# A change to a kernel

A Trainium2 kernel in raw Bass. Each change is traced through the code before it is run; then its result is given, and at the end why.

## The inputs

From the reference program:

~~~python
D_MODEL = 1024
BATCH = 1
SEQ = 256
DEPTH = 2
DEC_BATCH = 8
DEC_SEQ = 1
PAST_LEN = 2048
PAGE_SIZE = 128
S5_WIDTH = D_MODEL // 2
S5_GROUP = 16
S5_GROUPS = S5_WIDTH // S5_GROUP
S5_STATE = 64
GDN_HEAD_DIM = 128
GDN_WIDTH = D_MODEL // 2
GDN_HEADS = GDN_WIDTH // GDN_HEAD_DIM
GDN_CONV = 4
GDN_CHUNK = 64
QKV_WIDTH = 3 * GDN_WIDTH
D_FF = (7 * D_MODEL) // 2
N_EXPERTS = 8
TOP_K = 2
N_DENSE = (DEPTH + 1) // 2
N_MOE = DEPTH // 2
N_MOD = 6
NORM_EPS = 1e-6
L2_EPS = 1e-6
IN_SIZES = (S5_WIDTH, QKV_WIDTH, GDN_WIDTH, GDN_HEADS, GDN_HEADS, D_MODEL, D_MODEL)
IN_COLS = S5_WIDTH + QKV_WIDTH + GDN_WIDTH + 2 * GDN_HEADS + 2 * D_MODEL
kernel_name = 'hybrid_s5_gdn_adaln_moe_step'
~~~

The reference program's inputs, by name, type and shape:

~~~text
x_prompt: float32 [1, 256, 1024]
x_sample: float32 [8, 1, 1024]
c_prompt: float32 [1, 1024]
c_sample: float32 [8, 1024]
state_s5_re: float32 [2, 8, 32, 64]
state_s5_im: float32 [2, 8, 32, 64]
state_gdn: float32 [2, 8, 4, 128, 128]
state_conv: float32 [2, 8, 3, 1536]
g_mix: float32 [2, 1024]
g_ffn: float32 [2, 1024]
g_final: float32 [1024]
w_ada: float32 [2, 1024, 6144]
b_ada: float32 [2, 6144]
w_in: float32 [2, 1024, 4616]
s5_lambda_re: float32 [2, 32, 64]
s5_lambda_im: float32 [2, 32, 64]
s5_log_dt: float32 [2, 32]
s5_b_re: float32 [2, 32, 64, 16]
s5_b_im: float32 [2, 32, 64, 16]
s5_c_re: float32 [2, 32, 16, 64]
s5_c_im: float32 [2, 32, 16, 64]
s5_d: float32 [2, 512]
w_s5_glu: float32 [2, 512, 2048]
gdn_conv_w: float32 [2, 4, 1536]
gdn_a_log: float32 [2, 4]
gdn_dt_bias: float32 [2, 4]
gdn_norm_w: float32 [2, 128]
w_gdn_out: float32 [2, 512, 1024]
w_out: float32 [2, 1024, 1024]
w_ffn_gate_up: float32 [1, 1024, 7168]
w_ffn_down: float32 [1, 3584, 1024]
w_router: float32 [1, 1024, 8]
b_router: float32 [1, 8]
w_exp_gate_up: float32 [1, 8, 1024, 7168]
w_exp_down: float32 [1, 8, 3584, 1024]
~~~

## The kernel

This version passes the check below. Parts that the changes do not touch are left out, as marked.

~~~python
import math
from contextlib import ExitStack
import numpy as np
import concourse.bass as bass
from concourse import mybir
ALU = mybir.AluOpType
ACT = mybir.ActivationFunctionType
AX = mybir.AxisListType
F32 = mybir.dt.float32
F32R = mybir.dt.float32r
I32 = mybir.dt.int32
P = 128
D = 1024
SEQ = 256
NB = 8
N = SEQ + NB
KD = D // P
DEPTH = 2
S5W = D // 2
G5, C5, ST = 32, 16, 64
UT = S5W // P
# ... lines 22 to 24 left out
QT = 3 * NH
# ... lines 26 to 28 left out
FF = 7 * D // 2
FT = FF // P
NE = 8
CAP = 128
PASSES = -(-N // CAP)
EPS = 1e-6
SLOT = 8
RING = 7
SPL = 4
ADA_T = 6 * D // P
# ... lines 39 to 42 left out
UP_S, DOWN_S = 2 * FT * KD // SLOT, FT * KD // SLOT
FFN_S = UP_S + DOWN_S
# ... lines 45 to 47 left out
CH = 512
NCH = FF // CH
COLS = {}
_at = 0
for _n, _w in (("g_mix", KD), ("g_ffn", KD), ("b_ada", ADA_T), ("s5_d", UT), ("conv_w", TAPS * QT), ("gdn_w", 1),
               ("lam_re", JT), ("lam_im", JT), ("log_dt", JT), ("a_log", NH), ("dt_bias", NH), ("g_final", KD),
               ("b_router", NE)):
# ... lines 55 to 59 left out
def trunk_program(nc, x_in, c_in, cols_in, masks_in, iota_in, sel_in, bpk_in, cpk_in, s5s_in, gdn_in, conv_in,
                  wab_in, wr_in, w_in, y_out, s5_out, gdnp_out, gdns_out, conv_out):
    with ExitStack() as ctx:
        def sb(name, shape, dt=F32):
            return ctx.enter_context(nc.sbuf_tensor(name, shape, dt))
        sems = {}
        def sem(name):
            if name not in sems:
                sems[name] = ctx.enter_context(nc.semaphore(name))
            return sems[name]
        xT = sb("xT", [P, KD, N])
        hT = sb("hT", [P, KD, N])
        slab = sb("slab", [P, QT * (3 + N) + QT * N])
        raw = slab[:, 0:QT * (3 + N)].rearrange("p (a b) -> p a b", b=3 + N)
        cv = slab[:, QT * (3 + N):].rearrange("p (a b) -> p a b", b=N)
        arena = sb("arena", [P, 2 * FT * N])
        ring = sb("ring", [P, RING, SLOT * P])
        bpk = sb("bpk", [P, UT, 2, P])
        cpk = sb("cpk", [P, JT, 2, 32])
        ckk = sb("ckk", [P, JT, 2, 32])
        cols = sb("cols", [P, DEPTH, NCOL])
        masks = sb("masks", [P, len(MASKS), P])
        selw = sb("selw", [P, NE, NE])
        ones = sb("ones", [P, P])
        cT = sb("cT", [P, KD, 32])
        mods = sb("mods", [P, DEPTH, ADA_T, 1 + NB])
        whi = sb("whi", [P, SPL, SLOT * P], F32R)
        wlo = sb("wlo", [P, SPL, SLOT * P], F32R)
        s5s = sb("s5s", [P, DEPTH, JT, 2, NB])
        conv0 = sb("conv0", [P, DEPTH, QT, NB, 3])
        wab = sb("wab", [P, DEPTH, KD, 2 * NH])
        wr = sb("wr", [P, KD, NE])
        s5o = sb("s5o", [P, JT, 2, 1 + NB])
        cvo = sb("cvo", [P, QT, 1 + NB, 3])
        rstd = sb("rstd", [P, N])
        tmp = sb("tmp", [P, 2, N])
        ssb = tmp[:, 1, :]
        sm = sb("sm", [P, 19, JT])
        pw = sb("pw", [P, 7, JT])
        smi = sb("smi", [P, JT], I32)
        sx = sb("sx", [P, 4, JT * NB])
        gd = sb("gd", [P, 12, 3 * NH])
        dg = sb("dg", [NB, 2, NH, NB])
        rowb = sb("rowb", [P, 2, NH * NB])
        ktk = sb("ktk", [NH * NB, P])
# ... lines 105 to 111 stand in the diff
        arena_at, slab_at = where(arena), where(slab)
        def over(name, shape, base, at, dt=F32R):
            return nc.alloc_sbuf_tensor_at(name, shape, dt, offset=base + 4 * at)
        gates, adas = over("gates", [P, 2 * KD, N], where(whi), 0, F32), over("adas", [P, 512], where(whi), 2 * KD * N, F32)
        behind = 2 * KD * N + 512
        uT, zs = over("uT", [P, UT, N], where(whi), behind, F32), over("zs", [P, NH, N], where(whi), behind + UT * N, F32)
        ident, upper, strict, blk, blkT = (masks[:, i, :] for i in range(5))
        def ar(at, *shape):
            n = int(np.prod(shape))
            v = arena[:, at:at + n]
            if len(shape) == 2:
                return v.rearrange("p (a b) -> p a b", b=shape[1])
            if len(shape) == 3:
                return v.rearrange("p (a b c) -> p a b c", b=shape[1], c=shape[2])
            return v
        B1 = 1024
        cosT = ar(0, JT, HALF)
        sinT = ar(2 * B1, JT, 2, HALF)
        st = ar(6 * B1, 8, 2, SEQ)
        wrot = ar(10 * B1, 2, SEQ)
        rrot = [ar(10 * B1 + 512, 2, SEQ), ar(11 * B1, 2, SEQ)]
        prot = ar(11 * B1 + 512, 2, SEQ)
        sq = ar(6 * B1, KD, N)
        xsq = cv[:, 0:KD, :]
        nrm = ar(0, KD, N)
        onrm = hT[:, 0:NH, :]
        mats = {}
        for i, names in enumerate(("decT vn", "dec y", "ln vb", "lnT", "att", "e", "eT", "p", "pT", "kbg nwT", "kg", "qg")):
            for n in names.split():
                mats[n] = [ar(i * B1 + c * 512, NH, P) for c in range(NC)]
        s_pr = ar(5 * B1, NH, P)
        s0 = ar(5 * B1, NH * NB, P)
        vm = ar(0, NH * NB, P)
        oT = raw[:, 0:NH, 3:3 + N]
        osq = hT[:, NH:2 * NH, :]
# ... lines 147 to 164 stand in the diff
        full = [sem(f"full{b}") for b in range(8)]
        free = [sem(f"free{b}") for b in range(8)]
        group, order, reads = {}, [], [0] * 8
        ROT = 7
        def open_bank(pe, name, readers=1):
            b = len(order) % ROT
            if reads[b]:
                pe.wait_ge(free[b], reads[b])
            reads[b] += readers
            group[name] = (b, len(order) // ROT + 1, reads[b])
            order.append(name)
            return bank[b]
        def filled(eng, name):
            b, n, _ = group[name]
            eng.wait_ge(full[b], n)
# ... lines 180 to 185 stand in the diff
        landed = [sem(f"landed{r}") for r in range(RING)]
        used = sem("slots_used")
# ... lines 188 to 209 left out
        def then(eng, ins, name):
            count[name] = count.get(name, 0) + 1
            ins.then_inc(sem(name), 1)
            eng.wait_ge(sem(name), count[name])
        def takes(eng, ins, name):
            gives(ins, name)
            b, _, n = group[name]
            eng.wait_ge(free[b], n)
        LOADS = ("x", "c", "cols", "masks", "iota", "sel", "s5s", "conv0", "wab", "wr")
# ... lines 219 to 221 left out
        block = ctx.enter_context(nc.Block())
        TURN = 4
# ... lines 224 to 242 stand in the diff
            return [c for c in range(NCH) if m == KD * (c + 1) + SPL - 1]
        def turned_after(m):
# ... lines 245 to 256 left out
        def _(pe):
            def rms(tag):
                ps = open_bank(pe, ("rms",) + tag)
# ... lines 260 to 264 left out
                ins.then_inc(full[group[("rms",) + tag][0]], 1)
            def close(ins, name):
                ins.then_inc(full[group[name][0]], 1)
            def project(name, rhs, kt, readers=1):
                ps = open_bank(pe, name, readers)
# ... lines 270 to 272 left out
            def tok_logits(name, w):
                ps = open_bank(pe, name)
                for g in range(3):
                    m = P if g < 2 else NB
                    for k in range(KD):
                        ins = pe.matmul(ps[0:m, 8 * g:8 * g + 8], hT[:, k, P * g:P * g + m], w[:, k, :],
                                        start=k == 0, stop=k == KD - 1)
                close(ins, name)
            def bu(l, j):
                ps = open_bank(pe, ("bu", l, j))
                a = 32 * (j % 4)
                for c in range(2):
                    ins = pe.matmul(ps[:, c * SEQ:(c + 1) * SEQ], bpk[a:a + 32, j // 4, c, :],
                                    uT[a:a + 32, j // 4, 0:SEQ], start=True, stop=True)
                close(ins, ("bu", l, j))
            def batch4(name, fn, readers=1):
                ps = open_bank(pe, name, readers)
# ... lines 290 to 295 left out
            def ada_slots(n):
                for _ in range(n):
# ... lines 298 to 301 left out
                    for jj in range(2):
                        j = 2 * (at % 2) + jj
                        w = [weights(pe) for _ in range(4)][0]
                        i = (stream.pos if stream.blk else stream.pos - 1) % RING
                        ins = pe.matmul(bank[7][32 * j:32 * j + 32, :], cT[:, at // 2, :],
# ... lines 307 to 315 left out
            def ada_turn(l, rd):
                pe.wait_ge(sem("ada_copied"), rounds["n"])
                name = ("adt", l, rd)
                ps = open_bank(pe, name)
# ... lines 320 to 500 left out
            def gdn_samples(l, fill):
# ... lines 502 to 504 left out
                ps = open_bank(pe, name)
# ... lines 506 to 508 left out
                ps = open_bank(pe, name)
# ... lines 510 to 512 left out
                ps = open_bank(pe, name)
# ... lines 514 to 517 left out
                ps = open_bank(pe, name)
# ... lines 519 to 526 left out
                ps = open_bank(pe, name)
# ... lines 528 to 530 left out
                for i in range(NB):
                    name = ("so", l, i)
                    ps = open_bank(pe, name)
                    close(pe.matmul(ps[:, :], ktk[:, :], vm[0:hb, 4 * i:4 * i + 4, :].rearrange("p a b -> p (a b)"),
                                    start=True, stop=True), name)
            def drained():
                for b in range(8):
                    if reads[b]:
                        pe.wait_ge(free[b], reads[b])
            def split_product(o, part, xh, xl, first, last, begins):
                wh, wl = part(whi), part(wlo)
                for n, (w, x) in enumerate(((wh, xh), (wl, xh), (wh, xl))):
# ... lines 543 to 546 left out
            def dense():
                drained()
                BODY = 4 * RING
                with pe.Fori(0, UP_S // BODY) as it:
                    for s in range(BODY):
                        f, half = s // 2, s % 2
                        pe.wait_ge(sem("lo_done"), it * BODY + (s + 1))
                        if half == 0:
                            pe.wait_ge(sem("act_done"), it * (BODY // 2) + f if f >= 2 else it * (BODY // 2 - 1 + f) + 1)
                        for k in range(KD):
                            if s == 0 and k % 4 == 0:
                                pe.wait_ge(sem("hl_done"), k // 4 + 1)
                            ins = split_product(bank[2 * (f % 2) + half][:, 0:N],
                                                lambda t: t[:, s % SPL, k * P:(k + 1) * P], hh[:, k, :], hl[:, k, :],
                                                k == 0, k == KD - 1, k == 0)
                        if half:
                            ins.then_inc(sem("up_full"), 1)
                for m in range(KD):
                    if m >= 2:
                        pe.wait_ge(sem("down_taken"), m - 1)
                    for k in range(FT):
                        b = m * FT + k
                        s, i = UP_S + b // SLOT, b % SLOT
# ... lines 570 to 573 left out
                        ins = split_product(bank[4 + m % 2][:, 0:N], lambda t: t[:, s % SPL, i * P:(i + 1) * P],
# ... lines 575 to 578 left out
            def experts_setup():
                pe.wait_ge(ld["wr"], 16)
                pe.wait_ge(sem("h_act"), 4 * KD)
                pe.wait_ge(sem("h_smp"), 4)
                tok_logits(("rl",), wr)
                for g in range(3):
# ... lines 585 to 591 stand in the diff
                pe.wait_ge(sem("sel_done"), 1)
                ps = open_bank(pe, ("rank",))
                for g in range(4):
# ... lines 595 to 598 left out
                        ins = pe.matmul(o, ones[0:ka, 0:m], rt[0:ka, a, :], start=a == 0, stop=g == 3 and a == 2)
                    if g < 3:
                        ins = pe.matmul(o, upper[0:m, 0:m], rt[0:m, g, :], start=g == 0, stop=True)
# ... lines 602 to 633 stand in the diff
                        pe.wait_ge(sem("dcT_done"), q * 1 + 1)
                    if c >= 2:
                        pe.wait_ge(sem("turned_done"), q * NCH + (c - 1))
                    for t in range(CH // P):
                        ins = pe.transpose(bank[4 + c % 2][:, CAP * t:CAP * t + CAP], erow[0:CAP, c % 2, t * P:(t + 1) * P],
                                           ident[0:CAP, 0:CAP])
                    ins.then_inc(sem("turned_full"), 1)
                for s in range(UP_S):
# ... lines 642 to 644 left out
                        pe.wait_ge(sem("act_done"), q * NCH + (FT + 1 + c - 1))
                    w = [t[:, s % SPL, :] for t in (whi, wlo)]
# ... lines 647 to 653 stand in the diff
                    if k == KD - 1:
                        ins.then_inc(sem("up_full"), 1)
                    if k == TURN and c:
                        turn(c - 1)
                    if s in COMBINE:
# ... lines 659 to 664 stand in the diff
                            ins = pe.transpose(bank[4][0:CAP, P * t:P * t + m], dw[0:m, t, :], ident[0:m, 0:m])
                        ins.then_inc(sem("dcT_full"), 1)
                for s in range(DOWN_S):
                    m = UP_S + s
                    pe.wait_ge(sem("lo_done"), q * FFN_S + (base + m + 1))
                    if s % (CH // P) == 0:
                        pe.wait_ge(sem("turned_done"), q * NCH + (s // (CH // P) + 1))
                    w = [t[:, m % SPL, :] for t in (whi, wlo)]
                    for n, (x, part) in enumerate(((eh, 0), (eh, 1), (el, 0))):
                        for half in range(2):
                            ins = pe.matmul(bank[6 + half][0:CAP, :], x[:, s, :], w[part][:, CH * half:CH * half + CH],
                                            start=s == 0 and n == 0, stop=s == FT - 1 and n == 2)
                            if n == 0 and half == 0:
                                ins.then_inc(sem("spl_used"), 1)
                            if s == FT - 1 and n == 2:
# ... lines 680 to 688 stand in the diff
            mixer(1)
            rms(("ffn", 1))
            experts_setup()
            rounds_of(pe, Experts())
            for k in range(KD):
                pe.wait_ge(sem("sq_done"), KD * (count_rms(("end", 0)) - 1) + k + 1)
                ins = pe.matmul(bank[0][:, 0:N], ones[:, :], xsq[:, k, :], start=k == 0, stop=k == KD - 1)
            ins.then_inc(sem("end_full"), 1)
        @block.sync
        def _(sp):
            def segment(n0, n1, before, gone, each):
                def load(n, at=None):
                    sp.dma_start(ring[:, n % RING, :], w_in[n if at is None else at]).then_inc(landed[n % RING], 16)
# ... lines 702 to 705 left out
                with sp.Fori(0, whole) as i:
# ... lines 707 to 732 left out
            with sp.Fori(1, NE) as e:
# ... lines 734 to 736 left out
            with sp.If(most > CAP):
                with sp.Fori(1, PASSES) as a:
                    with sp.Fori(0, NE) as e:
                        expert_weights(a * NE + e, e, 0, FFN_S)
            sp.wait_ge(sem("y_done"), KD)
            sp.dma_start(y_out, hT[:, :, :]).then_inc(sem("y_out"), 16)
            sp.wait_ge(sem("y_out"), 16)
        @block.scalar
        def _(act):
# ... lines 746 to 751 left out
            act.dma_start(bpk[:, :, :, :], bpk_in[0]).then_inc(sem("b_in"), 16)
# ... lines 753 to 768 left out
            def shift(l, at, n):
                for k in range(KD):
                    act.wait_ge(sem("h_scaled"), KD * n + k + 1)
                    act.activation(hT[:, k, 0:SEQ], hT[:, k, 0:SEQ], ACT.Identity,
                                   bias=mods[:, l, at + k, 0:1]).then_inc(sem("h_act"), 1)
            def ada_copy(n):
# ... lines 775 to 777 left out
                act.activation(adas[:, :], bank[7][:, :], ACT.Copy).then_inc(sem("ada_copied"), 1)
# ... lines 779 to 789 left out
            def mixer(l):
# ... lines 791 to 848 left out
                for s in range(3):
                    if s:
                        fill(4 + 2 * s)
                    for c in range(NC):
                        for n in ("e", "eT"):
# ... lines 854 to 856 left out
                            gives(act.activation(mats[n][c], ps[:, :].rearrange("p (h t) -> p h t", h=NH), ACT.Copy), name)
                    fill(5 + 2 * s)
                for s in range(3):
                    fill(10 + 2 * s)
                    for c in range(NC):
                        name = ("yl", l, s, c)
                        ps = filled(act, name)
                        gives(act.activation(mats["y"][c], ps[:, :].rearrange("p (h t) -> p h t", h=NH), ACT.Copy), name)
                    fill(11 + 2 * s)
                fill(16)
                for c in range(NC):
                    name = ("wt", l, c)
                    ps = filled(act, name)
                    gives(act.activation(mats["nwT"][c], ps[:, :].rearrange("p (h t) -> p h t", h=NH), ACT.Copy,
                                         scale=-1.0), name)
                fill(17)
                for c in range(NC):
                    name = ("vn", l, c)
                    ps = filled(act, name)
                    gives(act.activation(mats["vn"][c], ps[:, :].rearrange("p (h t) -> p h t", h=NH), ACT.Copy), name)
# ... lines 877 to 879 left out
                    gives(act.activation(oT[:, :, P * c:P * c + P], ps[:, :].rearrange("p (h t) -> p h t", h=NH),
                                         ACT.Copy), name)
# ... lines 882 to 893 left out
            def high(r, land, m, count):
                act.wait_ge(landed[r], land)
                act.wait_ge(sem("spl_used"), count)
                act.activation(whi[:, m % SPL, :], ring[:, r, :], ACT.Copy).then_inc(sem("hi_done"), 1)
            squares("x_mix")
            act.wait_ge(sem("gs_out"), 16)
            for s in range(LAG):
# ... lines 901 to 905 left out
            for half in range(2):
                i = slice(4 * half, 4 * half + 4)
                act.wait_ge(sem("h_act"), KD + 4 * (half + 1))
                act.activation(hh[:, i, :], hT[:, i, :], ACT.Copy).then_inc(sem("hh_done"), 1)
            filled(act, ("y", 0, UT - 1))
            act.dma_start(bpk[:, :, :, :], bpk_in[1]).then_inc(sem("b_in"), 16)
            act.dma_start(cpk[:, :, :, :], cpk_in[1]).then_inc(sem("c5_in"), 16)
            BODY = 4 * RING
            def dense_tile(it, f):
                act.wait_ge(sem("up_full"), it * (BODY // 2) + (f + 1))
                act.wait_ge(sem("act_done"), it * (BODY // 2) + (f + 1))
                act.activation(sg[:, f % 2, :], bank[2 * (f % 2)][:, 0:N], ACT.Silu).then_inc(sem("silu_done"), 1)
                act.wait_ge(sem("act_done"), it * (BODY // 2) + (f + 2))
                act.activation(ahi[:, bass.ds(it * (BODY // 2) + f, 1), :], sg[:, f % 2:f % 2 + 1, :],
                               ACT.Copy).then_inc(sem("ah_done"), 1)
            with act.Fori(0, UP_S // BODY) as it:
                for s in range(BODY):
                    n = MIX0_END + s + LAG
                    high(n % RING, it * (16 * BODY // RING) + 16 * (n // RING + 1), s + LAG, it * BODY + (s + LAG + 1))
# ... lines 925 to 927 left out
            for s in range(UP_S + LAG, FFN_S):
# ... lines 929 to 931 left out
            squares("x_mix", KD)
            act.wait_ge(sem("gs_out"), 32)
# ... lines 934 to 966 stand in the diff
                    for c in silu_after(m):
                        act.wait_ge(sem("up_full"), q * NCH + (FT + c + 1))
                        act.wait_ge(sem("act_done"), q * NCH + (FT + 1 + c - 1))
                        act.activation(srow[0:CAP, c % 2, :], bank[2 * (c % 2)][0:CAP, :],
                                       ACT.Silu).then_inc(sem("silu_done"), 1)
                    for c in turned_after(m):
                        act.wait_ge(sem("turned_full"), q * NCH + (c + 1))
                        act.activation(eh[:, 4 * c:4 * c + 4, :],
                                       bank[4 + c % 2][:, 0:4 * CAP].rearrange("p (a b) -> p a b", b=CAP),
                                       ACT.Copy).then_inc(sem("eh_done"), 1)
                    if m == COMBINE[0]:
                        self.rows(g)
# ... lines 979 to 986 stand in the diff
        @block.vector
        def _(v):
            def d(ins):
                then(v, ins, "v")
# ... lines 991 to 995 left out
            def norm(l, which, g, at):
# ... lines 997 to 1003 left out
                takes(v, mean_root(ps, n, D), name)
# ... lines 1005 to 1007 left out
                hs = hT[:, :, SEQ:N]
# ... lines 1009 to 1011 left out
                for k in range(KD):
                    v.scalar_tensor_tensor(hT[:, k, 0:SEQ], xT[:, k, 0:SEQ], mod[:, at + 8 + k, 0:1], rstd[:, 0:SEQ],
# ... lines 1014 to 1018 left out
            def ts(o, a, s1, s2, op0, op1=ALU.bypass):
                if s2 is None:
# ... lines 1021 to 1075 left out
            def s5_gain(l):
# ... lines 1077 to 1094 left out
                W = [P, JT, 32]
# ... lines 1096 to 1106 left out
            def s5_samples(l):
# ... lines 1108 to 1111 left out
                W = [P, JT, NB]
# ... lines 1113 to 1176 left out
            def conv_samples(l):
                W = [P, QT, NB]
# ... lines 1179 to 1184 left out
                for t in range(1, TAPS):
                    src = conv0[:, l, :, :, t] if t < 3 else raw[:, :, 3 + SEQ:3 + N]
# ... lines 1187 to 1317 left out
            def gdn_samples(l, fill):
                hb = NH * NB
                W = [NB, NH, NB]
# ... lines 1321 to 1353 left out
                for i in range(NB):
                    name = ("so", l, i)
                    ps = filled(v, name)[:, :].rearrange("p (a b) -> p a b", b=P)
                    gives(v.tensor_tensor(s0[:, 4 * i:4 * i + 4, :], s0[:, 4 * i:4 * i + 4, :], ps, ALU.add), name)
# ... lines 1358 to 1378 left out
            def mixer(l):
# ... lines 1380 to 1394 left out
                for j in range(S5_STEPS):
# ... lines 1396 to 1400 left out
                    if j - 1 in ends:
                        ada_mod(*ADA_IN[l][ends.index(j - 1)])
                    if j in Y_AFTER:
                        s5_output(l, Y_AFTER.index(j))
# ... lines 1405 to 1418 left out
                for m in range(KD):
                    name = ("go", l, m)
                    takes(v, v.tensor_tensor(hT[:, m, :], gates[:, KD + m, :], filled(v, name)[:, 0:N], ALU.mult), name)
                    v.tensor_tensor(hT[:, m, :], hT[:, m, :], gates[:, m, :], ALU.add).then_inc(sem("merged"), 1)
                residual(lambda m: (filled(v, ("wo", l, m)), lambda ins: gives(ins, ("wo", l, m))), 16, "x_mix", mods[:, l])
            def residual(src, at, done, mod, tiles=range(KD)):
                for m in tiles:
                    ps, mark = src(m)
# ... lines 1427 to 1433 left out
            def s5_output(l, i):
                name = ("y", l, i)
                ps = filled(v, name)[:, 0:N]
                gives(v.scalar_tensor_tensor(uT[:, i, :], uT[:, i, :], col(l, "s5_d", i, 1), ps, ALU.mult, ALU.add), name)
                taken(v, name)
                v.tensor_copy(ini[:, 3:4], uT[:, i, 0:1]).then_inc(sem("y_sum"), 1)
            def route():
                lg = rtx[:, 0:3, :]
                d(v.memset(rtx[:, :, :], 0.0))
# ... lines 1443 to 1448 stand in the diff
                tt(lg[:, 0:2], ps[:, 0:2], bc(br[:, None, :], [P, 2, NE]), ALU.add)
                takes(v, v.tensor_tensor(lg[0:NB, 2:3], ps[0:NB, 2:3], bc(br[0:NB, None, :], [NB, 1, NE]), ALU.add), name)
                v.wait_ge(ld["sel"], 16)
                W = [P, 3, NE, NE]
                before, same = ar(at_e, 3, NE, NE), ar(at_e + CH, 3, NE, NE)
                mine, other = bc(lg[:, :, :, None], W), bc(lg[:, :, None, :], W)
                tt(before, other, mine, ALU.is_gt)
                tt(same, other, mine, ALU.is_equal)
                tt(same, same, bc(selw[:, None, :, :], W), ALU.mult)
                tt(before, before, same, ALU.add)
                d(v.tensor_reduce(rtx[:, 3:6, :], before, AX.X, ALU.add))
                d(v.tensor_scalar(rt[:, :, :], rtx[:, 3:6, :], 2.0, None, ALU.is_lt))
# ... lines 1461 to 1466 stand in the diff
                d(v.tensor_reduce(rtx[:, 9, 0:3], cw, AX.X, ALU.add))
                d(v.reciprocal(rtx[:, 9, 0:3], rtx[:, 9, 0:3]))
                tt(cw, cw, bc(rtx[:, 9, 0:3, None], [P, 3, NE]), ALU.mult)
                name = ("rank",)
                ps = filled(v, name)[:, 0:32].rearrange("p (g e) -> p g e", e=NE)
# ... lines 1472 to 1477 left out
                d(v.tensor_copy(pick[:, 0, :, 0:NE], pos))
                v.tensor_copy(pick[:, 1, :, 0:NE], cw).then_inc(sem("cnt_done"), 1)
# ... lines 1480 to 1516 stand in the diff
                        v.wait_ge(sem("silu_done"), q * NCH + (FT + c + 1))
                        v.tensor_tensor(erow[0:CAP, c % 2, :], srow[0:CAP, c % 2, :], bank[2 * (c % 2) + 1][0:CAP, :],
                                        ALU.mult).then_inc(sem("act_done"), 1)
                    for c in turned_after(m):
                        v.wait_ge(sem("eh_done"), q * NCH + (c + 1))
                        i = slice(4 * c, 4 * c + 4)
                        v.tensor_tensor(el[:, i, :], four(bank[4 + c % 2]), eh[:, i, :].bitcast(F32),
                                        ALU.subtract).then_inc(sem("turned_done"), 1)
                    if m - LAG in COMBINE:
# ... lines 1526 to 1534 stand in the diff
            norm(0, "ffn", "g_ffn", 24)
            v.tensor_copy(ini[:, 3:4], rstd[:, 0:1]).then_inc(sem("act_done"), 1)
            def low(m, count):
                v.wait_ge(sem("hi_done"), count)
                v.tensor_tensor(wlo[:, m % SPL, :], ring[:, (low.base + m) % RING, :], whi[:, m % SPL, :].bitcast(F32),
                                ALU.subtract).then_inc(sem("lo_done"), 1)
            low.base = MIX0_END
            low(0, 1)
            for half in range(2):
                v.wait_ge(sem("hh_done"), half + 1)
                i = slice(4 * half, 4 * half + 4)
                v.tensor_tensor(hl[:, i, :], hT[:, i, :], hh[:, i, :].bitcast(F32),
                                ALU.subtract).then_inc(sem("hl_done"), 1)
            for s in range(1, LAG):
                low(s, s + 1)
            BODY = 4 * RING
            def dense_tile(it, f):
                v.wait_ge(sem("silu_done"), it * (BODY // 2) + (f + 1))
                v.tensor_tensor(sg[:, f % 2, :], sg[:, f % 2, :], bank[2 * (f % 2) + 1][:, 0:N],
                                ALU.mult).then_inc(sem("act_done"), 1)
                v.wait_ge(sem("ah_done"), it * (BODY // 2) + (f + 1))
                i = bass.ds(it * (BODY // 2) + f, 1)
                v.tensor_tensor(alo[:, i, :], sg[:, f % 2:f % 2 + 1, :], ahi[:, i, :].bitcast(F32),
                                ALU.subtract).then_inc(sem("al_done"), 1)
            with v.Fori(0, UP_S // BODY) as it:
                for s in range(BODY):
                    low(s + LAG, it * BODY + (s + LAG + 1))
# ... lines 1562 to 1564 left out
            def down(m):
                v.wait_ge(sem("down_full"), m + 1)
                return bank[4 + m % 2], lambda ins: ins.then_inc(sem("down_taken"), 1)
            done = 0
            for s in range(UP_S + LAG, FFN_S):
                low(s, s + 1)
                if s == UP_S + 6:
                    s5_decay(1)
                if s == UP_S + 13:
                    s5_rotation(1)
                if s == UP_S + 20:
                    s5_gain(1)
                while done < KD and (FT * (done + 1) - 1) // SLOT + SPL <= s - UP_S:
# ... lines 1578 to 1589 left out
            d(mean_root(bank[0], 4, D))
# ... lines 1591 to 1593 left out
            for k in range(KD):
                v.scalar_tensor_tensor(hT[:, k, :], xT[:, k, :], col(0, "g_final", k, 1), rstd[:, :],
                                       ALU.mult, ALU.mult).then_inc(sem("y_done"), 1)
        @block.gpsimd
        def _(pool):
# ... lines 1599 to 1601 left out
            def tables(l):
# ... lines 1603 to 1609 left out
                while n < HALF:
                    W = [P, JT, n]
# ... lines 1612 to 1616 left out
                    p(pool.tensor_tensor(co, co, x, ALU.subtract))
# ... lines 1618 to 1676 left out
def _const():
# ... lines 1678 to 1686 left out
    iota = np.broadcast_to(np.arange(PASSES * CAP, dtype=np.float32), (P, PASSES * CAP)).copy()
    sel = np.broadcast_to((np.arange(NE)[None, :] < np.arange(NE)[:, None]).astype(np.float32), (P, NE, NE)).copy()
    return masks, iota, sel
def layouts(i):
# ... lines 1691 to 1693 left out
    masks, iota, sel = _const()
# ... lines 1695 to 1706 left out
    bpk = np.zeros((DEPTH, UT, 4, 2, C5, 2, 2, ST), np.float32)
    cpk = np.zeros((DEPTH, 2, ST, JT, 2, 2, C5), np.float32)
    for part, (bn, cn) in enumerate((("s5_b_re", "s5_c_re"), ("s5_b_im", "s5_c_im"))):
# ... lines 1710 to 1714 left out
    bpk = bpk.reshape(DEPTH, UT, P, 2, P).transpose(0, 2, 1, 3, 4)
# ... lines 1716 to 1767 left out
~~~

## The check

Each version is built for the chip and then run in the instruction-level simulator with its race detector on. The run must end, and the outputs must be finite and agree with the reference within bounds. A version can fail by a data race, a semaphore race, a deadlock, NaN or inf, wrong values, a read of memory that it has not written, or a refusal by the build. The simulator fills memory that was never written with NaN and refuses most reads of bytes that still belong to an earlier tile.

## Change 1, to the kernel above

~~~diff
--- before.py
+++ after.py
@@ -105,7 +105,7 @@
         ini = sb("ini", [P, 4])
         rt = sb("rt", [P, 3, NE])
         rtx = sb("rtx", [P, 12, NE])
-        pick = sb("pick", [P, 2, 3, NE + 1])
+        pick = sb("pick", [P, 2, 3, NE + 2])
         cnt = sb("cnt", [1, 1], I32)
         bank = [ctx.enter_context(nc.psum_tensor(f"bank{b}", [P, 512], F32)) for b in range(8)]
         where = lambda t: nc.lookup_mls(t).memorylocations[0].addr
@@ -147,18 +147,19 @@
         hh, hl = over("hh", [P, KD, N], slab_at, 0), over("hl", [P, KD, N], slab_at, KD * N)
         ahi, alo = over("ahi", [P, FT, N], arena_at, 0), over("alo", [P, FT, N], arena_at, FT * N)
         sg = tmp
-        htok = slab[:, 0:3 * D].rearrange("p (a b) -> p a b", b=D)
+        hth, htl = over("hth", [P, 3, D], slab_at, 0), over("htl", [P, 3, D], where(bpk), 0)
         acc = cv[:, 0:KD, :]
-        gh, gl = over("gh", [P, KD, CAP], arena_at, 0), over("gl", [P, KD, CAP], arena_at, KD * CAP)
+        PAIR = 2 * CAP
+        gh, gl = over("gh", [P, KD, PAIR], where(hT), 0), over("gl", [P, KD, PAIR], arena_at, 0)
         eh, el = over("eh", [P, FT, CAP], arena_at, 2 * B1), over("el", [P, FT, CAP], arena_at, 2 * B1 + FT * CAP)
         at_e = 2 * B1 + 2 * FT * CAP
         erow = ar(at_e, 2, CH)
         srow = ar(at_e + 2 * CH, 2, CH)
         ye = ar(at_e + 4 * CH, D)
         dcT = ar(at_e + 4 * CH + D, N)
-        dsel = ar(at_e + 4 * CH + D + N, 3, CAP)
-        dw = ar(at_e + 4 * CH + D + N + 3 * CAP, 3, CAP)
-        iota = ar(at_e + 4 * CH + D + N + 6 * CAP, PASSES * CAP)
+        dsel = over("dsel", [P, 3, PAIR], arena_at, at_e + 4 * CH + D + N)
+        dw = ar(at_e + 4 * CH + D + N + 3 * PAIR, 3, CAP)
+        iota = ar(at_e + 4 * CH + D + N + 3 * PAIR + 3 * CAP, PASSES * CAP)
         def col(l, name, i=0, w=None):
             at, width = COLS[name]
             return cols[:, l, at + i:at + i + (width - i if w is None else w)]
@@ -180,6 +181,9 @@
             return bank[b]
         def gives(ins, name):
             ins.then_inc(free[group[name][0]], 1)
+        def one_left(eng, name):
+            b, _, n = group[name]
+            eng.wait_ge(free[b], n - 1)
         def taken(eng, name):
             b, _, n = group[name]
             eng.wait_ge(free[b], n)
@@ -224,19 +228,24 @@
         LAG = SPL - 1
         COMBINE = range(2, 6)
         DCT = 8
-        GATHER = range(UP_S + 6, UP_S + 10)
+        GATHER = range(UP_S + 6, UP_S + 14, 2)
+        NP = NE // 2
+        def both(b):
+            return b[:, :].rearrange("p (a b) -> p a b", b=PAIR)
         def rounds_of(eng, body):
-            body.begin(0, None)
-            with eng.Fori(0, NE) as e:
-                body(e, e, e, None)
+            body.begin(0, 0, None)
+            with eng.Fori(0, NP) as i:
+                for s in range(2):
+                    body(i * 2 + s, i * 2 + s, i, i * 2 + s, s, None)
             body.end(NE)
             eng.wait_ge(sem("cnt_done"), 1)
             most = eng.value_load(cnt[0:1, 0:1])
             with eng.If(most > CAP):
                 with eng.Fori(1, PASSES) as a:
-                    body.begin(a * (NE + 1), a)
-                    with eng.Fori(0, NE) as e:
-                        body(a * NE + e, a * (NE + 1) + e, e, a)
+                    body.begin(a * (NE + 1), a * (NP + 1), a)
+                    with eng.Fori(0, NP) as i:
+                        for s in range(2):
+                            body(a * NE + i * 2 + s, a * (NE + 1) + i * 2 + s, a * (NP + 1) + i, i * 2 + s, s, a)
                     body.end(a * (NE + 1) + NE)
         ADAS = [(0, 0)] + ADA_IN[0] + ADA_IN[1]
         def silu_after(m):
@@ -585,7 +594,7 @@
                     m = P if g < 2 else NB
                     for half in range(2):
                         name = ("ht", g, half)
-                        ps = open_bank(pe, name)
+                        ps = open_bank(pe, name, 2)
                         for k in range(4):
                             ins = pe.transpose(ps[0:m, k * P:(k + 1) * P], hT[:, 4 * half + k, P * g:P * g + m], ident)
                         close(ins, name)
@@ -602,32 +611,38 @@
                 close(ins, ("rank",))
                 drained()
             class Experts:
-                def gather(self, m, g):
-                    if m == 0:
-                        pe.wait_ge(sem("dsel_done"), g * 1 + 1)
-                    for t in range(3):
-                        kk = P if t < 2 else NB
-                        ins = pe.matmul(bank[m // 4][:, CAP * (m % 4):CAP * (m % 4) + CAP],
-                                        htok[0:kk, t, m * P:(m + 1) * P], dsel[0:kk, t, :], start=t == 0, stop=t == 2)
-                    if m % 4 == 3:
-                        ins.then_inc(sem("gather_full"), 1)
+                def gather(self, i, pg):
+                    if i == 0:
+                        pe.wait_ge(sem("dsel_done"), pg * 1 + 1)
+                    if i >= 2:
+                        pe.wait_ge(sem("gh_done"), pg * 4 + (i - 1))
+                        pe.wait_ge(sem("gl_done"), pg * 4 + (i - 1))
+                    for m in (2 * i, 2 * i + 1):
+                        for part, src in enumerate((hth, htl)):
+                            for t in range(3):
+                                ins = pe.matmul(bank[2 * (i % 2) + part][:, PAIR * (m % 2):PAIR * (m % 2) + PAIR],
+                                                src[:, t, m * P:(m + 1) * P], dsel[:, t, :], start=t == 0, stop=t == 2)
+                    ins.then_inc(sem("gather_full"), 1)
                 def combine(self, m, g):
                     if m == 0:
                         pe.wait_ge(sem("ye_done"), g * 2 + 2)
                     pe.wait_ge(sem("down_taken"), g * KD + (KD + m - 1))
                     pe.matmul(bank[4 + m % 2][:, 0:N], ye[0:CAP, m * P:(m + 1) * P], dcT[0:CAP, :],
                               start=True, stop=True).then_inc(sem("down_full"), 1)
-                def begin(self, g, a):
-                    for m in range(KD):
-                        self.gather(m, g)
+                def begin(self, g, pg, a):
+                    for i in range(4):
+                        self.gather(i, pg)
                 def end(self, g):
                     for m in range(KD):
                         self.combine(m, g)
-                def __call__(self, q, g, e, a):
-                    expert(self, q, g)
-            def expert(self, q, g):
+                def __call__(self, q, g, pg, e, sub, a):
+                    expert(self, q, g, pg, sub)
+            def expert(self, q, g, pg, sub):
                 base = FFN_S
-                pe.wait_ge(sem("gl_done"), g * 2 + 2)
+                if sub == 0:
+                    pe.wait_ge(sem("gh_done"), pg * 4 + 4)
+                    pe.wait_ge(sem("gl_done"), pg * 4 + 4)
+                mine = slice(CAP * sub, CAP * sub + CAP)
                 def turn(c):
                     pe.wait_ge(sem("act_done"), q * NCH + (FT + 1 + c + 1))
                     if c == 0:
@@ -647,7 +662,7 @@
                     o = [bank[2 * (c % 2) + half][0:CAP, :] for half in range(2)]
                     for n, (x, part) in enumerate(((gh, 0), (gh, 1), (gl, 0))):
                         for half in range(2):
-                            ins = pe.matmul(o[half], x[:, k, :], w[part][:, CH * half:CH * half + CH],
+                            ins = pe.matmul(o[half], x[:, k, mine], w[part][:, CH * half:CH * half + CH],
                                             start=k == 0 and n == 0, stop=k == KD - 1 and n == 2)
                             if n == 0 and half == 0:
                                 ins.then_inc(sem("spl_used"), 1)
@@ -659,6 +674,7 @@
                         for m in range(2):
                             self.combine(2 * (s - COMBINE[0]) + m, g)
                     if s == DCT:
+                        pe.wait_ge(sem("dw_done"), g * 3 + 3)
                         pe.wait_ge(sem("down_taken"), g * KD + 2 * KD)
                         for t in range(3):
                             m = P if t < 2 else NB
@@ -680,9 +696,8 @@
                                 ins.then_inc(sem("ye_full"), 1)
                     if s == TURN:
                         turn(NCH - 1)
-                    if UP_S + s in GATHER:
-                        for m in range(2):
-                            self.gather(2 * (UP_S + s - GATHER[0]) + m, g + 1)
+                    if sub and UP_S + s in GATHER:
+                        self.gather(GATHER.index(UP_S + s), pg + 1)
             mixer(0)
             rms(("ffn", 0))
             dense()
@@ -934,33 +949,33 @@
             act.dma_start(iota, iota_in).then_inc(ld["iota"], 16)
             root(4)
             shift(1, 24, 3)
+            act.wait_ge(sem("pad_done"), 1)
             for g in range(3):
                 m = P if g < 2 else NB
                 for half in range(2):
                     name = ("ht", g, half)
                     ps = filled(act, name)
-                    gives(act.activation(htok[0:m, g, 512 * half:512 * half + 512], ps[0:m, :], ACT.Copy), name)
+                    gives(act.activation(hth[0:m, g, 512 * half:512 * half + 512], ps[0:m, :], ACT.Copy), name)
             act.wait_ge(sem("sel_done"), 1)
             act.activation(rtx[:, 6:9, :], rtx[:, 6:9, :], ACT.Exp).then_inc(sem("rexp_done"), 1)
             class Experts:
-                def gathered(self, half, g):
-                    act.wait_ge(sem("gather_full"), g * 2 + (half + 1))
-                    act.activation(gh[:, 4 * half:4 * half + 4, :],
-                                   bank[half][:, 0:4 * CAP].rearrange("p (a b) -> p a b", b=CAP),
+                def gathered(self, i, pg):
+                    act.wait_ge(sem("gather_full"), pg * 4 + (i + 1))
+                    act.activation(gh[:, 2 * i:2 * i + 2, :], both(bank[2 * (i % 2)]),
                                    ACT.Copy).then_inc(sem("gh_done"), 1)
                 def rows(self, g):
                     for half in range(2):
                         act.wait_ge(sem("ye_full"), g * 2 + (half + 1))
                         act.activation(ye[0:CAP, 512 * half:512 * half + 512], bank[6 + half][0:CAP, :],
                                        ACT.Copy).then_inc(sem("ye_done"), 1)
-                def begin(self, g, a):
-                    self.gathered(0, g)
-                    self.gathered(1, g)
+                def begin(self, g, pg, a):
+                    for i in range(4):
+                        self.gathered(i, pg)
                 def end(self, g):
                     self.rows(g)
-                def __call__(self, q, g, e, a):
-                    expert(self, q, g)
-            def expert(self, q, g):
+                def __call__(self, q, g, pg, e, sub, a):
+                    expert(self, q, g, pg, sub)
+            def expert(self, q, g, pg, sub):
                 for m in range(FFN_S):
                     n = MIX1_END + m
                     high(n % RING, q * (16 * FFN_S // RING) + 16 * (n // RING + 1), m, q * FFN_S + (FFN_S + m + 1))
@@ -979,8 +994,8 @@
                     if m == DCT + LAG:
                         act.wait_ge(sem("dcT_full"), q * 1 + 1)
                         act.activation(dcT[0:CAP, :], bank[4][0:CAP, 0:N], ACT.Copy).then_inc(sem("dcT_done"), 1)
-                    if m - LAG in GATHER and (m - LAG - GATHER[0]) % 2:
-                        self.gathered((m - LAG - GATHER[0]) // 2, g + 1)
+                    if sub and m - LAG in GATHER:
+                        self.gathered(GATHER.index(m - LAG), pg + 1)
             rounds_of(act, Experts())
             squares("x_ffn", KD)
             root(5)
@@ -1443,6 +1458,9 @@
                 d(v.memset(pick[:, :, :, :], -1.0))
                 d(v.memset(dcT, 0.0))
                 d(v.memset(acc, 0.0))
+                d(v.memset(dsel[:, 2, :].bitcast(F32), 0.0))
+                d(v.memset(htl[:, 2, :].bitcast(F32), 0.0))
+                v.memset(hth[:, 2, :].bitcast(F32), 0.0).then_inc(sem("pad_done"), 1)
                 name = ("rl",)
                 ps = filled(v, name)[:, 0:24].rearrange("p (g e) -> p g e", e=NE)
                 br = col(1, "b_router")
@@ -1461,6 +1479,14 @@
                 d(v.tensor_reduce(rtx[:, 9, 0:3], lg, AX.X, ALU.max))
                 v.tensor_tensor(rtx[:, 6:9, :], lg, bc(rtx[:, 9, 0:3, None], [P, 3, NE]),
                                 ALU.subtract).then_inc(sem("sel_done"), 1)
+                for g in range(3):
+                    m = P if g < 2 else NB
+                    for half in range(2):
+                        name = ("ht", g, half)
+                        i = slice(512 * half, 512 * half + 512)
+                        one_left(v, name)
+                        gives(v.tensor_tensor(htl[0:m, g, i], filled(v, name)[0:m, :], hth[0:m, g, i].bitcast(F32),
+                                              ALU.subtract), name)
                 v.wait_ge(sem("rexp_done"), 1)
                 cw = rtx[:, 6:9, :]
                 tt(cw, cw, rt[:, :, :], ALU.mult)
@@ -1480,37 +1506,44 @@
                 v.wait_ge(ld["iota"], 16)
                 v.wait_ge(sem("cnt_done"), 1)
             class Experts:
+                def columns(self, m, a):
+                    return iota[0:m, 0:CAP] if a is None else iota[0:m, bass.ds(a * CAP, CAP)]
+                def weigh(self, e, a):
+                    for t in range(3):
+                        m = P if t < 2 else NB
+                        p1, c1 = pick[0:m, 0, t, bass.ds(e, 1)], pick[0:m, 1, t, bass.ds(e, 1)]
+                        v.tensor_scalar(dw[0:m, t, :], self.columns(m, a), p1, c1, ALU.is_equal,
+                                        ALU.mult).then_inc(sem("dw_done"), 1)
                 def choose(self, e, a):
                     for t in range(3):
                         m = P if t < 2 else NB
-                        p1, c1 = pick[0:m, 0, t, bass.ds(e, 1)], pick[0:m, 1, t, bass.ds(e, 1)]
-                        columns = iota[0:m, 0:CAP] if a is None else iota[0:m, bass.ds(a * CAP, CAP)]
-                        v.tensor_scalar(dw[0:m, t, :], columns, p1, c1, ALU.is_equal, ALU.mult)
-                        ins = v.tensor_scalar(dsel[0:m, t, :], columns, p1, None, ALU.is_equal)
+                        for s in range(2):
+                            p1 = pick[0:m, 0, t, bass.ds(e + s, 1)]
+                            ins = v.tensor_scalar(dsel[0:m, t, CAP * s:CAP * s + CAP], self.columns(m, a), p1, None,
+                                                  ALU.is_equal)
                     ins.then_inc(sem("dsel_done"), 1)
-                def gathered(self, half, g):
-                    v.wait_ge(sem("gh_done"), g * 2 + (half + 1))
-                    i = slice(4 * half, 4 * half + 4)
-                    v.tensor_tensor(gl[:, i, :], four(bank[half]), gh[:, i, :].bitcast(F32),
-                                    ALU.subtract).then_inc(sem("gl_done"), 1)
+                def gathered(self, i, pg):
+                    v.wait_ge(sem("gather_full"), pg * 4 + (i + 1))
+                    v.tensor_copy(gl[:, 2 * i:2 * i + 2, :], both(bank[2 * (i % 2) + 1])).then_inc(sem("gl_done"), 1)
                 def add(self, m, g):
                     v.wait_ge(sem("down_full"), g * KD + (KD + m + 1))
                     v.tensor_tensor(acc[:, m, :], acc[:, m, :], bank[4 + m % 2][:, 0:N],
                                     ALU.add).then_inc(sem("down_taken"), 1)
-                def begin(self, g, a):
+                def begin(self, g, pg, a):
+                    self.choose(0, a)
                     for half in range(2):
                         v.memset(bank[6 + half][0:CAP, :], 0.0).then_inc(sem("ye_full"), 1)
-                    self.choose(0, a)
-                    self.gathered(0, g)
-                    self.gathered(1, g)
+                    self.weigh(0, a)
+                    for i in range(4):
+                        self.gathered(i, pg)
                 def end(self, g):
                     for m in range(KD):
                         self.add(m, g)
                     v.wait_ge(sem("down_taken"), g * KD + 2 * KD)
-                def __call__(self, q, g, e, a):
-                    expert(self, q, g, e, a)
+                def __call__(self, q, g, pg, e, sub, a):
+                    expert(self, q, g, pg, e, sub, a)
             four = lambda b: b[:, 0:4 * CAP].rearrange("p (a b) -> p a b", b=CAP)
-            def expert(self, q, g, e, a):
+            def expert(self, q, g, pg, e, sub, a):
                 for m in range(FFN_S):
                     low(m, q * FFN_S + (FFN_S + m + 1))
                     for c in silu_after(m):
@@ -1526,9 +1559,11 @@
                         for t in range(2):
                             self.add(2 * (m - LAG - COMBINE[0]) + t, g)
                     if m == UP_S:
-                        self.choose(e + 1, a)
-                    if m - LAG in GATHER and (m - LAG - GATHER[0]) % 2:
-                        self.gathered((m - LAG - GATHER[0]) // 2, g + 1)
+                        self.weigh(e + 1, a)
+                        if sub:
+                            self.choose(e + 1, a)
+                    if sub and m - LAG in GATHER:
+                        self.gathered(GATHER.index(m - LAG), pg + 1)
             v.memset(ones[:, :], 1.0).then_inc(sem("ones_done"), 1)
             v.wait_ge(ld["masks"], 16)
             mixer(0)
~~~

### Trace

1. Hunks in order.
 - `pick` widens from NE+1 to NE+2.
 - `htok` becomes `hth` (slab_at, 0) and `htl` (where(bpk), 0), both [P,3,D] F32R. `gh` moves onto hT and `gl` to arena 0, both with PAIR=256 columns. `dsel` becomes F32R with 256 columns, and `dw` and `iota` shift.
 - `one_left` is added. GATHER becomes UP_S+6, 8, 10, 12. `rounds_of` runs NP=4 trips of two bodies with pair index pg.
 - PE: ht banks get 2 readers, gather uses banks 0..3, `dw_done` is waited, and the gh/gl wait is only at sub 0.
 - Scalar: waits `pad_done`, writes `hth`, copies `gh` per i.
 - Vector: pad memsets, `htl` subtraction, `weigh` split from `choose`, `gl` as a copy.

2. Index of `pick`. In sub 1, `self.choose(e + 1, a)` has e = 2i+1, so the last trip gives e+1 = 8, and with s=1 the column is 9. The width is 10, so it is in bounds. `memset(pick, -1.0)` covers columns 8 and 9, and -1 matches no iota value. `weigh(e+1)` reaches 8.

3. Sizes in the arena. `gl` is 8*256 = 2048 floats and ends at 2*B1, where `eh` starts. at_e = 2048+2*28*128 = 9216. dcT ends at 9216+2048+1024+264 = 12552. dsel takes 768 to 13320, dw 384 to 13704, iota 384 to 14088. The arena holds 2*28*264 = 14784. The mats end at 12*1024 = 12288, and `alo` reaches further but belongs to the dense layer, earlier. No overlap is found.

4. `gh` on hT: 2048 floats against 2112. The last printed readers of hT are `tok_logits` and the six transposes. PE issues the gather after them, and the Scalar write waits `gather_full`. The Trainium skill's TensorE page says matmuls complete in program order, so those reads are finished. The final write of hT by Vector follows `end_full`, which PE raises after all gh reads.

5. `hth` is 3072 floats in slab, and raw is 12*267 = 3204, so `acc` in cv is clear of it. Does `htl`, 3072 floats, overrun bpk (4*2*128 = 1024)? cpk is 16*2*32 = 1024 and ckk is 1024, declared directly after, so 3072 ends exactly at the end of ckk. `gates` (4224 floats over whi's 4096) already relies on such adjacency. All three hold S5 data whose last load is `bpk_in[1]`/`cpk_in[1]`, before mixer 1.

6. Could the early memset of `htl[:, 2, :]` hit ckk while PE still reads it? Vector did `filled(v, ("y", 1, i))` for every S5 output in mixer 1, so those matmuls are complete. htl rows 0 and 1 are written only after an ht bank is filled, later still. For `hth[:, 2, :]`, floats 2048..3071 of raw, the convolution readers of mixer 1 lie in left-out lines. The later residual and norm chain depends on their results.

7. Padding. Gather now contracts all 128 partitions for t=2. `hth`, `htl` and `dsel` row 2 are each memset to zero on every partition; later writes touch 0:NB. The Scalar write of hth waits `pad_done`, and the dsel and htl memsets pass through `d`. Thus no unwritten byte enters and 0*NaN cannot arise. The memsets write F32 through a bitcast into F32R tensors; the Trainium skill does not say whether a producer check minds this. Zero has the same bits either way.

8. Two readers on ht. `open_bank(pe, name, 2)` sets n = old+2. Scalar gives, so free = n-1. Vector waits n-1 in `one_left`, reads bank and hth, then gives n. Only Scalar can produce n-1, since Vector's own give follows. The two reads of one bank are thus serial, with no collision. `drained()` waits the full n. One PSUM input in the subtraction is legal.

9. Is there a cycle in routing? PE issues rl and six ht groups (seven banks, ROT 7) before waiting `sel_done`. Vector raises pad_done first and sel_done before its ht loop. Scalar waits pad_done, copies ht, then waits sel_done. Rank reuses rl's bank, already taken. The chain moves.

10. Gather banks. i=0: banks 0,1; i=1: 2,3; i=2: 0,1; i=3: 2,3. Each bank finishes one 256-column group before the next `start`, so clearing bits of the bank harms nothing. i=2 waits gh_done and gl_done >= 4pg+1, i=3 >= 4pg+2. Scalar reads the even bank and Vector the odd one, so they are separate. In the loop the first gather is at s=6, after `turn(NCH - 1)` at s=4 waited act_done for chunk 6, which covers the reads of banks 0,1; chunk 5 in banks 2,3 is older.

11. Counts. begin: pg 0 gives gather_full 4, gh_done 4, gl_done 4. Trip i=0, sub 0 waits 4. Sub 1 gathers pg+1 = 1, reaching 8, and trip i=1 waits 8. Trip 3 gathers group 4, reaching 20. Pass a=1 starts at pg = 5, waiting from 20. Sub 1 has no gh wait, but its data came with sub 0 and is not rewritten until PE's down phase, behind `gather_full`.

12. dsel. One dsel_done per pair: 1 from begin, 2 at i=0 sub 1, and PE waits pg+1. Can `choose` overwrite dsel under a running gather? Vector passed gather_full 4pg+4 in `gathered` first. The slice `CAP*sub` of gh matches column half s of dsel.

13. dw. Each `weigh` adds 3; begin gives 3, expert 0 at UP_S gives 6. PE at DCT waits 3g+3: 3 for g=0, 27 for pass 1's g=9 start plus its own, 30, reached by begin's tenth weigh. Reuse of dw at m=56 follows Scalar's `dcT_full` wait at m=11, carried through hi_done.

14. Does PE stall itself at s=10 on gh_done? It already waited lo_done for m=66, whose high and low come after the gathered step at m=65 on both engines. Scalar at m=65 needs only slot 61 used, and PE gathers after m=62. No cycle.

15. Arithmetic. The even bank holds exact selections of rounded values, and `gh` copies them; the odd bank holds residuals for `gl`. The hi/lo split is kept.

16. The riskiest new access is `htl` over bpk, cpk and ckk, closed by the exact 3072 sum and by Vector's `filled(v, name)` of the S5 outputs. Second is the F32 memset feeding F32R matmuls, left unresolved by any printed rule. No printed line leads to a failure, so the expected result is a pass.

Verdict before the run: it passes the check (chance of passing: 77 in 100).

### Result

The version passed the check. It also gave the right result on a Trainium2 chip.

## Why change 1 passed

A near version failed with a data race:

~~~text
PsumBankConflict: PSUM bank conflict (core 0): Activation READ(bank0) and the earlier DVE READ(bank0) both use PSUM bank 0, partitions 0-31, and nothing orders them: the earlier instruction is DVE instruction #1349 and engine Activation is only synchronized with DVE instructions through #1343.
Prior Instruction I-17027 : DVE TensorCopy wait:S[gather_full]>=1 out=[dt.float32r@gl_60_set:[[2048, 128], [1, 256]]] in=[dt.float32@bank0_set+256:[[512, 128], [1, 256]]] 
Current Instruction I-11751 : ACT Activation wait:S[gather_full]>=1 out=[dt.float32r@gh_59_set:[[2048, 128], [1, 256]]] in=[dt.float32@bank0_set:[[512, 128], [1, 256]], 0, 1, 0] func=ActivationFunctionType.Copy 
~~~

From that version to this one:

~~~diff
--- before.py
+++ after.py
@@ -231,4 +231,6 @@
         GATHER = range(UP_S + 6, UP_S + 14, 2)
         NP = NE // 2
+        def both(b):
+            return b[:, :].rearrange("p (a b) -> p a b", b=PAIR)
         def rounds_of(eng, body):
             body.begin(0, 0, None)
@@ -619,5 +621,5 @@
                         for part, src in enumerate((hth, htl)):
                             for t in range(3):
-                                ins = pe.matmul(bank[m % 4][:, PAIR * part:PAIR * part + PAIR],
+                                ins = pe.matmul(bank[2 * (i % 2) + part][:, PAIR * (m % 2):PAIR * (m % 2) + PAIR],
                                                 src[:, t, m * P:(m + 1) * P], dsel[:, t, :], start=t == 0, stop=t == 2)
                     ins.then_inc(sem("gather_full"), 1)
@@ -960,6 +962,5 @@
                 def gathered(self, i, pg):
                     act.wait_ge(sem("gather_full"), pg * 4 + (i + 1))
-                    act.activation(gh[:, 2 * i, :], bank[2 * i % 4][:, 0:PAIR], ACT.Copy)
-                    act.activation(gh[:, 2 * i + 1, :], bank[(2 * i + 1) % 4][:, 0:PAIR],
+                    act.activation(gh[:, 2 * i:2 * i + 2, :], both(bank[2 * (i % 2)]),
                                    ACT.Copy).then_inc(sem("gh_done"), 1)
                 def rows(self, g):
@@ -1524,6 +1525,5 @@
                 def gathered(self, i, pg):
                     v.wait_ge(sem("gather_full"), pg * 4 + (i + 1))
-                    v.tensor_copy(gl[:, 2 * i, :], bank[2 * i % 4][:, PAIR:])
-                    v.tensor_copy(gl[:, 2 * i + 1, :], bank[(2 * i + 1) % 4][:, PAIR:]).then_inc(sem("gl_done"), 1)
+                    v.tensor_copy(gl[:, 2 * i:2 * i + 2, :], both(bank[2 * (i % 2) + 1])).then_inc(sem("gl_done"), 1)
                 def add(self, m, g):
                     v.wait_ge(sem("down_full"), g * KD + (KD + m + 1))
~~~

It holds because the two copies that start on the same semaphore read different banks. The change drops Vector's old `gh_done` wait, which had ordered its read of a gather bank behind Scalar's. Now both engines wait only for `gather_full` at `pg * 4 + (i + 1)`.

The separation comes from `bank[2 * (i % 2) + part]`. The high part fills bank 0 or 2, read by Scalar through `both(bank[2 * (i % 2)])`. The residual fills bank 1 or 3, read by Vector through `both(bank[2 * (i % 2) + 1])`. PE refills a pair at i=2 and i=3 only after both `gh_done` and `gl_done`.

The near version wrote both parts of one m into `bank[m % 4]`, at columns 0 and 256. Its message names that pair: I-17027, the Vector copy from bank 0 +256, and I-11751, the Scalar copy from bank 0 +0. Both waited for `gather_full>=1`, with nothing between them.

The rule is in the message and the Trainium skill's PSUM page: two engines may not access one bank and quadrant at once, two reads at disjoint columns included. By that page such a collision is error 1004 and mostly wrong data on the chip; the near version was not run there.

The trace in hindsight. Step 10 decided it: "Scalar reads the even bank and Vector the odd one", with refills held back by both done counts. The recounts agree: `dw` waits of 3 and 30, `gh_done` at 4, 8 and 20, the 3072-float `htl`, the arena end at 14088.

Step 6 on the convolution readers of `raw` rests on left-out lines, and so does "slot 61 used" in step 14, which needs an unprinted offset of `spl_used`. The pass settles, for the checker, the F32 memsets that feed F32R matmuls (step 7) and the `htl` overlay. The right result on the chip agrees. Step 16 ranked the `htl` overlay as riskiest; the near run failed instead at the bank split that step 10 had closed.

To carry over. When a change lets Scalar and Vector start on the same semaphore after a matmul group, instead of one behind the other, list the PSUM bank each reads for every index. Disjoint columns of one bank do not separate them, even for two reads.
